# A change to a kernel

A Trainium2 kernel in Tile for eight cores. Each change is traced through the code before it is run; then its result is given, and at the end why.

## The inputs

From the reference program:

~~~python
D_MODEL = 1024
BATCH = 1
SEQ = 1024
DEPTH = 2
HEAD_DIM = 64
SWA_HEADS = 8
SWA_KV_HEADS = 2
SWA_WINDOW = 128
SWA_BLOCK = SWA_WINDOW
RWKV_HEADS = 8
RWKV_DIM = RWKV_HEADS * HEAD_DIM
RWKV_W_LORA = 64
RWKV_A_LORA = 64
RWKV_G_LORA = 128
RWKV_GN_EPS = 64e-5
NSA_HEADS = 16
NSA_KV_HEADS = 4
CMP_LEN = 32
CMP_STRIDE = 16
CMP_HIDDEN = 256
SEL_LEN = 64
N_SEL = 8
NSA_WINDOW = 256
NSA_QBLOCK = 64
N_BRANCH = 3
D_FF = 2816
CONV_WIDTH = 3
NORM_EPS = 1e-6
N_EVEN = (DEPTH + 1) // 2
N_ODD = DEPTH // 2
SWA_Q_COLS = SWA_HEADS * HEAD_DIM
SWA_KV_COLS = SWA_KV_HEADS * HEAD_DIM
SWA_COLS = SWA_Q_COLS + 2 * SWA_KV_COLS
RWKV_SPLITS = (RWKV_DIM, RWKV_DIM, RWKV_DIM, RWKV_W_LORA, RWKV_A_LORA, RWKV_G_LORA)
RWKV_COLS = sum(RWKV_SPLITS)
HY_COLS = SWA_COLS + RWKV_COLS
HY_OUT = SWA_Q_COLS + RWKV_DIM
NSA_KV_COLS = NSA_KV_HEADS * HEAD_DIM
NSA_SPLITS = (NSA_HEADS * HEAD_DIM,) + (NSA_KV_COLS,) * 6 + (NSA_HEADS * N_BRANCH,)
NSA_COLS = sum(NSA_SPLITS)
~~~

The reference program's inputs, by name, type and shape, before any split over the cores:

~~~text
x: bfloat16 [1, 1024, 1024]
mix_pre_g: bfloat16 [2, 1024]
mix_post_g: bfloat16 [2, 1024]
ffn_pre_g: bfloat16 [2, 1024]
ffn_post_g: bfloat16 [2, 1024]
hy_w_in: bfloat16 [1, 1024, 2560]
hy_w_out: bfloat16 [1, 1024, 1024]
swa_sinks: bfloat16 [1, 8]
rwkv_mu: bfloat16 [1, 1792]
rwkv_w0: bfloat16 [1, 512]
rwkv_w2: bfloat16 [1, 64, 512]
rwkv_a0: bfloat16 [1, 512]
rwkv_a2: bfloat16 [1, 64, 512]
rwkv_g2: bfloat16 [1, 128, 512]
rwkv_k_k: bfloat16 [1, 512]
rwkv_k_a: bfloat16 [1, 512]
rwkv_r_k: bfloat16 [1, 8, 64]
rwkv_ln_g: bfloat16 [1, 512]
rwkv_ln_b: bfloat16 [1, 512]
nsa_w_in: bfloat16 [1, 1024, 2608]
nsa_w_out: bfloat16 [1, 1024, 1024]
nsa_cmp_pos_k: bfloat16 [1, 32, 64]
nsa_cmp_w1_k: bfloat16 [1, 32, 64, 256]
nsa_cmp_w2_k: bfloat16 [1, 256, 64]
nsa_cmp_pos_v: bfloat16 [1, 32, 64]
nsa_cmp_w1_v: bfloat16 [1, 32, 64, 256]
nsa_cmp_w2_v: bfloat16 [1, 256, 64]
ffn_w_up: bfloat16 [2, 1024, 5632]
ffn_conv_w: bfloat16 [2, 3, 2816]
ffn_conv_b: bfloat16 [2, 2816]
ffn_w_down: bfloat16 [2, 2816, 1024]
~~~

## The kernel

This version passes the check below. Parts that the changes do not touch are left out, as marked.

~~~python
import contextlib
import numpy as np
import ml_dtypes
from concourse import mybir
import concourse.bass as bass
from concourse.kernels.custom_comms import mesh
BF = mybir.dt.bfloat16
F32 = mybir.dt.float32
I32 = mybir.dt.int32
ACT = mybir.ActivationFunctionType
ALU = mybir.AluOpType
AX = mybir.AxisListType.X
# ... lines 13 to 18 left out
def _bf(a):
    return np.asarray(a, np.float32).astype(ml_dtypes.bfloat16)
def _tables():
    t = {}
    t["ident"] = _bf(np.eye(128))
    t["identf"] = np.eye(128, dtype=np.float32)
# ... lines 25 to 28 left out
    swa = np.zeros((8, 128, 2, 256), np.float32)
# ... lines 30 to 33 left out
    t["swa"] = _bf(swa.reshape(8, 128, 512))
    s = np.arange(128)[:, None]
    u = np.arange(128)[None, :]
    same = (s // 64) == (u // 64)
    strict = (same & (s < u)).astype(np.float32)
    incl = (same & (s <= u)).astype(np.float32)
    t["m1"] = _bf(np.concatenate([strict, incl, strict, incl], 1))
    t["mlow"] = _bf(np.tile((same & (s > u)).astype(np.float32), (1, 4)))
    sc = np.ones((128, 512), np.float32)
    sc[:, ::64] = 0
    t["scan"] = sc
    b2 = np.zeros((128, 2), np.float32)
# ... lines 46 to 51 stand in the diff
            s8[2 * qq + h, qq, 64 * h:64 * h + 64] = -1
    t["s8"] = s8.reshape(8, 512)
    pos = np.arange(1024)
    kc = np.zeros((64, 1024), np.float32)
    kc[1:4] = 256 * (pos // 256)
    kc[4:7] = pos % 256
    kc[32] = 1
    for j in range(16):
        kc[33 + j, 64 * j:64 * j + 64] = 1
    t["kcon"] = _bf(kc)
    kw = np.zeros((64, 1280), np.float32)
# ... lines 63 to 66 left out
    t["kwcon"] = _bf(kw)
    ce = np.arange(64) * 16 + 31
    kcc = np.zeros((64, 64), np.float32)
    kcc[1:4, :63] = (256 * (ce // 256))[:63]
    kcc[4:7, :63] = (ce % 256)[:63]
    t["kccon"] = _bf(kcc)
    qc = np.zeros((4, 64, 4, 4, 128), np.float32)
    for g in range(4):
        for r in range(4):
            sl = np.float32(2.0 ** (-8.0 * (4 * g + r + 1) / 16))
            s1 = np.float32(_bf(sl))
            s2 = np.float32(_bf(sl - s1))
            s3 = np.float32(_bf(sl - s1 - s2))
            for a, v in enumerate((s1, s2, s3)):
# ... lines 81 to 83 left out
    t["qcon"] = _bf(qc.reshape(4, 64, 2048))
    tri = np.zeros((2, 128, 256), np.float32)
    cm = np.zeros((2, 128, 4, 64), np.float32)
    fo = np.zeros((2, 128, 4, 16), np.float32)
    cb = np.zeros((2, 128, 4, 16), np.float32)
    lower = np.where(u <= s, 0.0, NEG)
    blk = np.arange(16)[None, :]
    for p in range(2):
        tri[p, :, 128 * p:128 * p + 128] = lower
        tri[p, :, 128 * p + 128:] = NEG
        for i in range(4):
# ... lines 95 to 98 left out
            f = np.zeros((128, 16))
# ... lines 100 to 116 left out
def kernel(tc, ins, outs):
    nc = tc.nc
    V, S, G, PE, SY = nc.vector, nc.scalar, nc.gpsimd, nc.tensor, nc.sync
# ... lines 120 to 123 left out
    with tc.sbuf_pool(name="st", bufs=1) as st, tc.sbuf_pool(name="w1", bufs=1) as wp, \
# ... lines 125 to 129 left out
        def PB(shape, dt=F32):
            phase["n"] += 1
            nb = phase["nb"]
            pool = phase["b"] if phase["n"] % (nb + 2) < nb else pb
            return pool.tile(shape, dt, tag="b", name="psb")
# ... lines 135 to 142 left out
        def load_const(n, dt, pre=None, parts=None):
            a = tabs[n]
            src = a[:, :] if pre is None else a[ds(pre, 1)].rearrange("o p f -> p (o f)")
            t = st.tile([src.shape[0], src.shape[1]], dt, name="c_" + n)
            SY.dma_start(out=t[:], in_=src)
            return t
        def mm(out, l, r, a=True, z=True):
            return PE.matmul(out, l, r, start=a, stop=z)
# ... lines 151 to 162 left out
        with tc.psum_pool(name="pwu", bufs=1) as pwu:
# ... lines 164 to 166 left out
        ident = load_const("ident", BF)
# ... lines 168 to 261 left out
        one = st.tile([128, 1], F32, name="one")
        V.memset(one[:], 1.0)
        loaded = [S.preload_act_table_set("natural_log_exp_and_others")]
        def rsqrt(v, n):
            ti = tp.tile([128, 8], I32, name="rs_i")
# ... lines 267 to 285 left out
        def order(inst, dep):
            tc.add_manual_dep(inst.ins, dep.ins.name,
                              mybir.DependencyInfo(mybir.DependencyClass.NoSync, mybir.DependencyReason.DATA),
                              reason="table order")
# ... lines 290 to 293 left out
        def act(out, src, func, **kw):
            i = S.activation(out, src, func, **kw)
            if loaded[0] is not None:
                order(i, loaded[0])
            return i
        def inv_rms(src, bias, scale=1.0 / 1024):
# ... lines 300 to 303 left out
        def prep(g, src=None, after=None):
            src = x if src is None else src
            ss = tp.tile([128, 2], F32, name="ssA")
            halves(ss, lambda n: H(src, n), after=after)
            A = tp.tile([128, 1], F32, name="sA")
            V.tensor_tensor(out=A[:], in0=ss[:, 0:1], in1=ss[:, 1:2], op=ALU.add)
            xg = tp.tile([128, 1024], BF, name="xg", tag="xg", bufs=1)
            for n in range(2):
                (V if src is not x else G).tensor_tensor(out=H(xg, n), in0=H(src, n), in1=H(g, n), op=ALU.mult)
            return A, xg
        evac, vevac = [], []
        def spread(srcs, nwarm, pw=None):
            mine = tp.tile([128, 8, 128], BF, name="mine", bufs=1)
            with tc.psum_pool(name="pt", bufs=4) as ptp, contextlib.ExitStack() as es:
                for c in range(4):
                    pt = ptp.tile([128, 2, 128], F32, name="pt")
                    for k in range(2):
                        for j, (t, dg) in enumerate(srcs):
                            mm(pt[:, k, :], t[:, 256 * c + 128 * k:256 * c + 128 * k + 128], dg[:],
                               j == 0, j == len(srcs) - 1)
                    if c % 2 == 0:
                        vevac.append(V.tensor_copy(mine[:, 2 * c:2 * c + 2], pt[:]))
                    else:
                        evac.append(S.activation(mine[:, 2 * c:2 * c + 2], pt[:], ACT.Copy))
                if pw is None:
                    pw = es.enter_context(tc.psum_pool(name="pw", bufs=1)).tile([128, 512], F32, name="pw")
                for _ in range(nwarm):
                    mm(pw[:, 0:256], ident[:], mine[:, 0:2, :])
            hT = [wp.tile([128, 8, 2, 128], BF, tag="hT%d" % c, name="hT%d" % c) for c in range(4)]
            with tc.collective(replica_groups=GROUPS, shared_outs=[t[:] for t in hT], sems=4) as cc:
                incs = [cc.remote_dma_broadcast_einops(hT[c][:], mine[:, 2 * c:2 * c + 2], remote_sem=cc.sems[c],
                                                       repeat="R p k t -> S p R k t") for c in range(4)]
                for c in range(4):
                    cc.wait_inc(cc.sems[c], incs[c], acquire=[hT[c][:]])
            return hT
        lastdg = [None]
        def diag(r, r2=None):
            dg = tp.tile([128, 128], BF, name="dg")
            if r2 is None:
                V.tensor_scalar(out=dg[:], in0=ident[:], scalar1=r[:], scalar2=None, op0=ALU.mult)
            else:
                lastdg[0] = V.tensor_scalar(out=dg[:], in0=ident[:], scalar1=r[:], scalar2=r2[:], op0=ALU.mult, op1=ALU.mult)
            return dg
        def gather_first(pre):
            A, xg = pre
            r, ri = inv_rms(A[:], eps[:])
            table("exp_and_others", ri)
            return spread([(xg, diag(r))], 26), ri, evac[-1]
        lastmm = [None]
        HALVES = ((0, 512), (512, 1024))
        PIECES = ((0, 512), (512, 768), (768, 1024))
        def out_proj(pm, lhs, w):
# ... lines 356 to 362 stand in the diff
            h = tp.tile([128, 2], F32, name="q_h")
            with contextlib.ExitStack() as es:
                if g_next is not None:
                    A, xg = pre
                    mgg = tp.tile([128, 1024], BF, name="mgg", tag="b2k", bufs=4)
                    sb = tp.tile([128, np_], F32, name="sb")
                    sc = tp.tile([128, np_], F32, name="sc")
# ... lines 370 to 376 stand in the diff
                    src = pm[a // 512][:, a % 512:a % 512 + b - a]
                    junk = tp.tile([128, 512], BF, name="junk")
                    S.activation(junk[:, 0:b - a], src, ACT.Square, accum_out=ss[:, j:j + 1])
                    V.tensor_tensor(out=mg[:, a:b], in0=src, in1=g_post[:, a:b], op=ALU.mult)
                    if j == 0 and np_ == 2:
                        V.tensor_scalar(out=h[:, 1:2], in0=ss[:, 0:1], scalar1=1.0 / 1024, scalar2=1e-6,
                                        op0=ALU.mult, op1=ALU.add)
                    if j == 1 and np_ == 3:
                        V.tensor_tensor(out=h[:, 0:1], in0=ss[:, 0:1], in1=ss[:, 1:2], op=ALU.add)
                        V.tensor_scalar(out=h[:, 1:2], in0=h[:, 0:1], scalar1=1.0 / 1024, scalar2=1e-6,
                                        op0=ALU.mult, op1=ALU.add)
                    if j == np_ - 1:
                        r1, ri = inv_rms(ss[:, j:j + 1], h[:, 1:2])
                    if g_next is None:
                        continue
                    junk = tp.tile([128, 512], BF, name="junk")
                    S.activation(junk[:, 0:b - a], mg[:, a:b], ACT.Square, accum_out=sc[:, j:j + 1])
                    jk = tp.tile([128, 512], BF, name="junkv")
                    V.scalar_tensor_tensor(out=jk[:, 0:b - a], in0=mg[:, a:b], scalar=2.0, in1=x[:, a:b], op0=ALU.mult,
                                           op1=ALU.mult, accum_out=sb[:, j:j + 1])
                    gm = (G if j == np_ - 2 else V).tensor_tensor(out=mgg[:, a:b], in0=mg[:, a:b], in1=g_next[:, a:b], op=ALU.mult)
                if g_next is None:
                    return mg, r1
                t = tp.tile([128, 6], F32, name="q_t")
                b0, c0 = sb[:, 0:1], sc[:, 0:1]
                if np_ == 3:
                    V.tensor_tensor(out=t[:, 0:1], in0=b0, in1=sb[:, 1:2], op=ALU.add)
                    V.tensor_tensor(out=t[:, 1:2], in0=c0, in1=sc[:, 1:2], op=ALU.add)
                    b0, c0 = t[:, 0:1], t[:, 1:2]
                V.tensor_scalar(out=t[:, 2:3], in0=r1[:], scalar1=1.0 / 1024, scalar2=None, op0=ALU.mult)
                V.tensor_tensor(out=t[:, 3:4], in0=b0, in1=sb[:, j:j + 1], op=ALU.add)
                V.tensor_scalar(out=t[:, 4:5], in0=sc[:, j:j + 1], scalar1=c0, scalar2=r1[:], op0=ALU.add, op1=ALU.mult)
                tl = V.tensor_tensor(out=t[:, 5:6], in0=t[:, 4:5], in1=t[:, 3:4], op=ALU.add)
                order(gm, tl)
                r2, ri = inv_rms(t[:, 5:6], Ab[:], scale=t[:, 2:3])
                d2 = tp.tile([128, 128], BF, name="dg")
                S.activation(d2[:], ident[:], ACT.Copy, scale=r2[:])
                d12 = diag(r2, r1)
                hT = spread([(xg, d2), (mgg, d12)], 14, pw)
            if func is not None:
                table(func, evac[-1])
            for n in range(2):
                u = V.scalar_tensor_tensor(out=H(x, n), in0=H(mg, n), scalar=r1[:], in1=H(x, n), op0=ALU.mult, op1=ALU.add)
                order(u, vevac[-1])
            return hT
        def fl(t):
            return t[:].rearrange("p a b -> p (a b)")
        def proj(ps, w, c0, m, hT, part=None):
# ... lines 425 to 429 left out
        def proj2(w, hT, c0, c1, m=128):
# ... lines 431 to 435 left out
        def layer0(hT):
            stage = contextlib.ExitStack()
            with tc.sbuf_pool(name="l0", bufs=1) as L, tc.sbuf_pool(name="l0t", bufs=2) as lt, stage:
# ... lines 439 to 441 left out
                def T(shape, name, dt=BF):
                    return L.tile(shape, dt, name=name, tag=TAGS.get(name, name))
                def project(c0):
                    p_ = PD([128, 2, 512])
# ... lines 446 to 501 left out
                prt = PB([128, 128])
                PE.transpose(prt[0:8, :], rn, identf[:])
                rnT = T([8, 128], "rnT", F32)
                V.tensor_copy(rnT[:], prt[0:8, :])
                prn = PB([128, 512])
# ... lines 507 to 511 left out
                G.tensor_scalar(out=avn[:], in0=tha[:], scalar1=-0.5, scalar2=-0.5, op0=ALU.mult, op1=ALU.add)
# ... lines 513 to 515 left out
                G.memset(EP[:, :, 0:1], 1.0)
                S.activation(EP[:, :, 1:65], v8(Lc), ACT.Exp)
                EN = T([128, 512], "EN")
                S.activation(EN[:], Lc[:], ACT.Exp, scale=-1.0)
                EC = T([128, 8], "EC", F32)
                S.activation(EC[:], v8(Lc)[:, :, 63], ACT.Exp)
                ECj = T([64, 2, 8], "ECj", F32)
                G.tensor_copy(ECj[:, 0, :], EC[0:64, :])
                G.tensor_copy(ECj[:, 1, :], EC[64:128, :])
# ... lines 525 to 535 left out
                V.tensor_scalar(out=kp[:], in0=avn[:], scalar1=nka[:, 0:1], scalar2=oka[:, 0:1], op0=ALU.mult, op1=ALU.add)
# ... lines 537 to 540 left out
                vT = shifted(ps_v, 1, "vT")
                ps_qk = project(256)
                qT = T([64, 1024], "qT")
                S.activation(qT[:], fl(ps_qk)[0:64, :], ACT.Copy, scale=0.125)
                kT = T([64, 1152], "kT")
                G.memset(kT[:, 0:128], 0.0)
                S.activation(kT[:, 128:1152], fl(ps_qk)[64:128, :], ACT.Copy)
                ps_g = project(512)
                Vt = T([128, 8, 128], "Vt")
# ... lines 550 to 555 stand in the diff
                stage.enter_context(psum(6, 0))
                AMa, AMk, AMr, AMs = (T([128, 8, 128], n) for n in ("AMa", "AMk", "AMr", "AMs"))
                Ap = [T([128, 8, 128], "Apa"), T([128, 8, 128], "Apb")]
                ApT = [T([128, 8, 128], "ATa"), T([128, 8, 128], "ATb")]
                X = [T([128, 8, 128], "Xa"), T([128, 8, 128], "Xb")]
                Btok = T([128, 8, 64], "Btok")
                Ktok = T([128, 8, 64], "Ktok")
                mask = lambda t, o: t[:, 128 * o:128 * o + 128].unsqueeze(1).to_broadcast([128, 4, 128])
                def chunk(h, lhs, j, dst, m, eng):
                    hr = slice(64 * h, 64 * h + 64)
                    p_ = PB([128, 4, 128])
                    for q in range(4):
                        mm(p_[:, q, :], lhs[hr, 128 * q:128 * q + 128], AR[hr, q, j, :])
                    o = dst[:, 4 * h:4 * h + 4, :]
                    if eng is V:
                        V.tensor_tensor(out=o, in0=p_[:], in1=m, op=ALU.mult)
                    else:
                        S.activation(o, p_[:], ACT.Copy)
                        G.tensor_tensor(out=o, in0=o, in1=m, op=ALU.mult)
                for h in range(2):
                    hr = slice(64 * h, 64 * h + 64)
                    chunk(h, Bt, 0, AMa, mask(m1, 0), V)
                    psA = PB([128, 4, 128])
# ... lines 579 to 581 left out
                hq = lambda t, a: t[:, a:a + 4, :].rearrange("p q (h j) -> p h q j", h=2)
                tv = lambda t: t.rearrange("p (h q) j -> p h q j", h=2)
                ptk = PB([128, 4, 128], BF)
                for q in range(4):
                    PE.transpose(ptk[:, q, :], AR[:, q, 0, :], ident[:])
                V.tensor_copy(tv(X[0][:, :, 0:64]), hq(ptk, 0))
                for h in range(2):
# ... lines 589 to 595 stand in the diff
                    Bc = T([128, 512], "Bc")
                    Kc = T([128, 512], "Kc")
                    G.tensor_tensor(out=v8(Bc), in0=v8(Bt), in1=ecb, op=ALU.mult)
                    G.tensor_tensor(out=v8(Kc), in0=v8(Kt), in1=ecb, op=ALU.mult)
                    pt2 = PB([128, 8, 128], BF)
                    for q in range(4):
                        PE.transpose(pt2[:, q, :], Bc[:, 128 * q:128 * q + 128], ident[:])
                    for q in range(4):
                        PE.transpose(pt2[:, 4 + q, :], Kc[:, 128 * q:128 * q + 128], ident[:])
                    S.activation(tv(Btok), hq(pt2, 0), ACT.Copy)
                    S.activation(tv(Ktok), hq(pt2, 4), ACT.Copy)
                sg = {}
                def side_gate():
                    gl = gl_sh
                    ti_ = S.activation(gl[:], gl[:], ACT.Tanh, scale=0.5)
                    table("natural_log_exp_and_others", ti_)
                    G.tensor_scalar(out=gl[:], in0=gl[:], scalar1=0.5, scalar2=0.5, op0=ALU.mult, op1=ALU.add)
                    sg["g"] = gl
                gt = T([128, 8, 64], "gt")
                bon = T([128, 2, 4], "bon", F32)
                def side_bonus():
                    pg = PB([128, 8, 64])
                    for i in range(8):
                        mm(pg[:, i, :], sg["g"][:, 128 * i:128 * i + 128], g2[:])
                    S.activation(gt[:], pg[:], ACT.Copy)
                    rkk = T([128, 512], "rkk")
                    G.tensor_tensor(out=rkk[:], in0=kp[:], in1=r[:], op=ALU.mult)
                    pbo = PB([128, 4, 2])
# ... lines 624 to 634 stand in the diff
                    for h in range(2):
                        px = PB([128, 4, 128])
                        for q in range(4):
                            ti = 4 * h + q
                            mm(px[:, q, :], ident[:], X[xi][:, ti, :], True, False)
                            mm(px[:, q, :], at[:, ti, :], X[xi][:, ti, :], False, True)
                        if h == 0:
                            V.tensor_copy(X[1 - xi][:, 0:4, :], px[:])
                        else:
                            S.activation(X[1 - xi][:, 4:8, :], px[:], ACT.Copy)
                        if st_i < 5:
                            pT = PB([128, 4, 128])
                            for q in range(4):
                                ti = 4 * h + q
                                mm(pT[:, q, :], Ap[st_i % 2][:, ti, :], at[:, ti, :])
                            S.activation(ApT[(st_i + 1) % 2][:, 4 * h:4 * h + 4, :], pT[:], ACT.Copy)
                        if st_i < 4:
                            pA = PB([128, 4, 128])
                            for q in range(4):
                                ti = 4 * h + q
                                mm(pA[:, q, :], at[:, ti, :], Ap[st_i % 2][:, ti, :])
                            V.tensor_copy(Ap[(st_i + 1) % 2][:, 4 * h:4 * h + 4, :], pA[:])
                    xi = 1 - xi
                    if st_i in sides:
                        sides[st_i]()
# ... lines 660 to 681 stand in the diff
                        ti = 4 * h + q
                        mm(pr[:, q, :], X[:, ti, 0:64], AMr[:, ti, :], True, False)
                        mm(pr[:, q, :], ident[:, 64 * h:64 * h + 64], AR[:, q, 1, :], False, True)
                    S.activation(RT[:, 4 * h:4 * h + 4, :], pr[:], ACT.Copy)
                negm = T([128, 8], "negm", F32)
                sm = T([128, 8], "sm", F32)
                rec = T([128, 8], "rec", F32)
                Pm = T([128, 8, 256], "Pm")
                sw = {}
                def fill_s(i):
                    if i % 4 == 0:
                        sw["s"] = PD([128, 4, 256])
                    pS = sw["s"]
                    b = i % 4
                    mm(pS[:, b, :], qT[:, 128 * i:128 * i + 128], kT[:, 128 * i:128 * i + 256], True, False)
                    bo = 256 if i == 0 else 0
                    mm(pS[:, b, :], ident[:], swab[:, bo:bo + 256], False, True)
                    if i % 2:
                        n2 = negm[:, i - 1:i + 1]
                        V.reduce_max(n2, pS[:, b - 1:b + 1, :], axis=AX)
                        V.tensor_scalar(out=n2, in0=n2, scalar1=sink, scalar2=-1.0, op0=ALU.max, op1=ALU.mult)
                        for j in (i - 1, i):
                            act(Pm[:, j, :], pS[:, j % 4, :], ACT.Exp, bias=negm[:, j:j + 1], accum_out=sm[:, j:j + 1])
                def fill_sum():
                    es = T([128, 8], "es", F32)
                    act(es[:], negm[:], ACT.Exp, bias=sink)
                    V.tensor_tensor(out=sm[:], in0=sm[:], in1=es[:], op=ALU.add)
                    V.reciprocal(rec[:], sm[:])
                def fill_pt(a):
                    pT = PD([128, 8, 128], BF)
                    for b in range(4):
                        for e in range(2):
                            PE.transpose(pT[:, 2 * b + e, :], Pm[:, 4 * a + b, 128 * e:128 * e + 128], ident[:])
                    PT = lt.tile([128, 8, 128], BF, name="swaPT")
                    S.activation(PT[:], pT[:], ACT.Copy)
                    sw[a] = PT
                def fill_o(a):
                    pO = PD([128, 4, 64])
                    for b in range(4):
                        i = 4 * a + b
                        if i > 0:
                            mm(pO[:, b, :], sw[a][:, 2 * b, :], Vt[:, i - 1, 0:64], True, False)
                        mm(pO[:, b, :], sw[a][:, 2 * b + 1, :], Vt[:, i, 0:64], i == 0, True)
# ... lines 725 to 784 stand in the diff
                return pm
        def ffn_layer(f, hT):
            wu, cv, wd = f["wu"], f["cv"], f["wd"]
            recs = []
            for i in range(3):
                m = 128 if i < 2 else 96
                if i == 0:
                    pg, pv = proj2(wu, hT, 0, 352)
                else:
                    pg = PD([128, 2, 512])
                    proj(pg, wu, 128 * i, m, hT)
                c1 = tp.tile([128, 1024], F32, name="c1", tag="f4k")
                ev = S.activation(c1[0:m], fl(pg)[0:m], ACT.Identity, scale=cv[0:m, i, 2:3], bias=cv[0:m, i, 3:4])
                V.scalar_tensor_tensor(out=c1[0:m, 1:1024], in0=fl(pg)[0:m, 0:1023], scalar=cv[0:m, i, 1:2],
                                       in1=c1[0:m, 1:1024], op0=ALU.mult, op1=ALU.add)
                V.scalar_tensor_tensor(out=c1[0:m, 2:1024], in0=fl(pg)[0:m, 0:1022], scalar=cv[0:m, i, 0:1],
                                       in1=c1[0:m, 2:1024], op0=ALU.mult, op1=ALU.add)
                if i == 0:
                    first = ev
                ge = tp.tile([128, 1024], BF, name="ge", tag="b2k", bufs=4)
                gi = act(ge[0:m], c1[0:m], ACT.Gelu_apprx_tanh)
                if i > 0:
                    pv = PD([128, 2, 512])
                    proj(pv, wu, 352 + 128 * i, m, hT)
                ac = tp.tile([128, 8, 128], BF, name="ac", tag="b2k", bufs=4)
                V.tensor_tensor(out=ac[0:m].rearrange("p a b -> p (a b)"), in0=fl(pv)[0:m], in1=ge[0:m], op=ALU.mult)
                rc = tp.tile([128, 8, 128], BF, name="rc", tag="rc%d" % i, bufs=1)
# ... lines 812 to 814 left out
            pm = PM()
            def dn(i, kk, a, b):
                m = 128 if i < 2 else 96
                return mm(pm[a // 512][:, a % 512:a % 512 + b - a], recs[i][0:m, kk, :], wd[i][0:m, kk, a:b],
# ... lines 819 to 823 left out
            for a, b in HALVES:
                for kk in range(8):
                    lastmm[0] = last = dn(2, kk, a, b)
            return pm, last, first
        hT, ri, sent = gather_first(prep(g_mix_pre, xb))
        load_cols(sent)
        for d in (win(128, 640 + g4 * 64), win(192, 1792 + pid * 64), win(256, pid * 64), win(320, 512 + g4 * 64),
# ... lines 831 to 836 stand in the diff
        swab = load_const("swa", BF, pid)
        lng = row_bc(ins["rwkv_ln_g"][0][ds(pid * 64, 64)], 64, "lng", st)
        lnb = row_bc(ins["rwkv_ln_b"][0][ds(pid * 64, 64)], 64, "lnb", st)
        g_mix_post = grow("mix_post_g", 0)
        w_out = load_wout(ins["hy_w_out"][0], True)
        ffn = load_ffn(0)
        g_next = grow("ffn_pre_g", 0)
        pre = prep(g_next, after=ri)
        pm = layer0(hT)
        hT = cross(pm, g_mix_post, pre, g_next, "gelu_apprx_tanh_and_others")
        g_post = grow("ffn_post_g", 0)
        g_next = grow("mix_pre_g", 1)
        pre = prep(g_next)
        with psum(0, 3):
            pm, last, early = ffn_layer(ffn, hT)
# ... lines 852 to 857 left out
        sync_after(nd, last)
        for j, o in enumerate((1024, 1280, 1536, 2048, 1792, 2304)):
            SY.dma_start(out=nw[:, :, 256 + 64 * j:320 + 64 * j], in_=nsw[:, :, ds(o + gq * 64, 64)])
        SY.dma_start(out=nw[:, :, 640:652], in_=nsw[:, :, ds(2560 + gq * 12, 12)])
        with tc.sbuf_pool(name="l1", bufs=1) as L, tc.sbuf_pool(name="l1t", bufs=2) as np1:
            def T(shape, name, dt=BF):
                return L.tile(shape, dt, name=name)
            def LC(n, dt, pre=None, rows=None, dst=None):
                a = tabs[n]
                src = a[:, :] if pre is None else a[ds(pre, 1)].rearrange("o p f -> p (o f)")
                if dst is None:
                    t = T([src.shape[0], src.shape[1]], "c_" + n, dt)
                    dst = t[:]
                else:
                    t = None
                late(SY.dma_start(out=dst, in_=src))
# ... lines 874 to 877 left out
            Q = T([128, 4, 4, 128], "Q")
# ... lines 879 to 881 left out
            LC("qcon", BF, gq, dst=Q[64:128].rearrange("p a b c -> p (a b c)"))
            LC("kcon", BF, dst=ksT[64:128, :])
            LC("kwcon", BF, dst=kwT[64:128, :])
            LC("kccon", BF, dst=kcT[64:128, :])
# ... lines 886 to 896 left out
            w1s, w2s, poss = [], [], []
            for nm in ("k", "v"):
                w1 = T([128, 16, 256], "cw1" + nm)
                late(SY.dma_start(out=w1[:], in_=ins["nsa_cmp_w1_" + nm][0].rearrange("(m l) d f -> (l d) m f", l=2)))
                w2 = T([128, 2, 64], "cw2" + nm)
                late(SY.dma_start(out=w2[:], in_=ins["nsa_cmp_w2_" + nm][0].rearrange("(a p) d -> p a d", p=128)))
                po = T([128, 16], "cpo" + nm)
                pa = ins["nsa_cmp_pos_" + nm][0].rearrange("(m l) d -> l d m", l=2)
                for l in range(2):
                    late(SY.dma_start(out=po[64 * l:64 * l + 64, :], in_=pa[l]))
# ... lines 907 to 913 stand in the diff
                kc2 = [T([128, 1024], "kc2"), T([128, 1024], "vc2")]
                for a in range(2):
                    sr = fl(ps)[64 * a:64 * a + 64, :]
                    first = V.tensor_copy(kc2[a][0:64, :], sr)
                    S.activation(kc2[a][64:128, 0:1023], sr[:, 1:1024], ACT.Copy)
                g_mix_post = grow("mix_post_g", 1)
                with_dep = []
                g_next = grow("ffn_pre_g", 1)
                pre = prep(g_next)
# ... lines 923 to 927 left out
                S.activation(kwT[0:64, 256:1280], fl(ps2)[64:128, :], ACT.Copy)
                for m in range(2):
                    pq = PB([128, 512])
                    for k in range(8):
                        mm(pq[:], nw[:, k, 128 * m:128 * m + 128], hTd[k // 2][:, ds(par, 1), :, k % 2, :], k == 0, k == 7)
                    for e in range(2):
                        dst = Q[0:64, :, 2 * m + e, :]
                        src = pq[64 * e:64 * e + 64, :].rearrange("p (i t) -> p i t", i=4)
                        if e == 0:
# ... lines 937 to 950 stand in the diff
                        mx = np1.tile([128, 4], F32, name="wmx")
                        for r in range(4):
                            pS = PB([128, 384])
                            mm(pS[:], Q[:, i, r, :], kwT[:, ds(par * 128 + 256 * i, 384)], True, False)
                            mm(wide(pS[:]), ident[:], wide(wm[:]), False, True)
                            V.reduce_max(mx[:, r:r + 1], pS[:], axis=AX)
# ... lines 957 to 959 left out
                        ps_ = PB([1, 4, 128])
                        for r in range(4):
                            mm(ps_[:, r, :], nw_[:, r:r + 1], ident[:])
                        S.activation(Q[64:65, i], ps_[:], ACT.Copy)
                wins = win_steps()
                vcm = T([64, 64], "vcm")
                for a in range(2):
                    hd = T([128, 2, 63], "hd%d" % a)
                    ph = PB([128, 2, 63])
                    for fh in range(2):
                        for m in range(16):
                            if m % 8 == 0:
                                next(wins, None)
                            mm(ph[:, fh, :], w1s[a][:, m, 128 * fh:128 * fh + 128], kc2[a][:, 2 * m:2 * m + 993:16],
                               m == 0, m == 15)
                    for fh in range(2):
                        hdi = act(hd[:, fh, :], ph[:, fh, :], ACT.Gelu_apprx_tanh, bias=pbias[:, 2 * a + fh:2 * a + fh + 1])
                    po = PB([64, 64])
                    for fh in range(2):
                        if a == 0:
                            mm(po[:, 0:63], w2s[0][:, fh, :], hd[:, fh, :], fh == 0, fh == 1)
                        else:
                            mm(po[0:63, :], hd[:, fh, :], w2s[1][:, fh, :], fh == 0, fh == 1)
                    if a == 0:
                        V.tensor_copy(kcT[0:64, 0:63], po[:, 0:63])
                    else:
                        V.tensor_copy(vcm[0:63, :], po[0:63, :])
                pg = PB([128, 4, 12])
# ... lines 988 to 992 left out
                gti = act(gate[:], pg[:], ACT.Tanh, scale=0.5)
                order(gti, hdi)
                table("natural_log_exp_and_others", gti)
                V.tensor_scalar(out=gate[:], in0=gate[:], scalar1=0.5, scalar2=0.5, op0=ALU.mult, op1=ALU.add)
# ... lines 997 to 1016 left out
            with tc.psum_pool(name="ps", bufs=3) as psp, tc.psum_pool(name="pm", bufs=2) as pmp, \
                    tc.psum_pool(name="pi", bufs=1) as pip:
                bc = lambda a, n=64: a.unsqueeze(len(a.shape)).to_broadcast([*a.shape, n])
# ... lines 1020 to 1030 left out
                def cmp_scores(b):
                    pc = M([128, 2, 4, 64])
# ... lines 1033 to 1051 left out
                def cmp_select():
                    e4, sm, _ = cs[1]
# ... lines 1054 to 1080 left out
                def cmp_out(b):
                    _, _, pnb = cs[b]
# ... lines 1083 to 1093 left out
                def sel_max(i):
# ... lines 1095 to 1097 left out
                    for r in range(4):
                        for c in range(nc_):
                            n0 = 512 * c
                            w = min(512, nk - n0)
                            last = c == nc_ - 1
# ... lines 1103 to 1112 left out
                def soft_pv(i, kind):
                    nb = 3 if kind == 2 else 2 * (i + 1)
                    st_ = {}
# ... lines 1116 to 1135 left out
                    def product(b, P):
                        if b == 0:
                            st_["po"] = po = pb.tile([128, 4, 65], F32, tag="b", name="po")
                            mm(po[:].rearrange("p a b -> p (a b)"), zer[:, 0:128], zer[:, 0:260], True, False)
                        po = st_["po"]
# ... lines 1141 to 1199 left out
            pm = PM()
            orw = orv[:].rearrange("p (g w) a b -> p w g a b", w=2)
            out_proj(pm, lambda kk: orw[:, ds(par, 1), kk // 2, kk % 2, :], w_out)
            hT = cross(pm, g_mix_post, pre, g_next, "gelu_apprx_tanh_and_others")
        g_post = grow("ffn_post_g", 1)
        with psum(0, 3):
            pm, last, early = ffn_layer(ffn, hT)
# ... lines 1207 to 1221 left out
~~~

## The check

Each version is built for the chip and then run in the instruction-level simulator with its race detector on. The run must end, and the outputs must be finite and agree with the reference within bounds. A version can fail by a data race, a semaphore race, a deadlock, NaN or inf, wrong values, a read of memory that it has not written, or a refusal by the build. The simulator fills memory that was never written with NaN and refuses most reads of bytes that still belong to an earlier tile. Tile gives a tile its slot at its first write; tiles of one tag take their slots in the order in which the code first writes them, while other ready work may be reordered; a deadlock over slots is found when the kernel is built.

## Change 1, to the kernel above

~~~diff
--- before.py
+++ after.py
@@ -46,6 +46,9 @@
     b2[:64, 0] = 1
     b2[64:, 1] = 1
     t["b2"] = _bf(b2)
+    cen = np.zeros((128, 64), np.float32)
+    cen[64:] = np.eye(64) - 1.0 / 64
+    t["cen"] = _bf(cen)
     s8 = np.zeros((8, 4, 128), np.float32)
     for qq in range(4):
         for h in range(2):
@@ -356,7 +359,7 @@
             for a, b in PIECES:
                 for kk in range(8):
                     lastmm[0] = mm(pm[a // 512][:, a % 512:a % 512 + b - a], lhs(kk), w[:, kk, a:b], kk == 0, kk == 7)
-        def cross(pm, g_post, pre, g_next, func, PIECES=PIECES):
+        def cross(pm, g_post, pre, g_next, func, PIECES=PIECES, nwarm=12):
             mg = tp.tile([128, 1024], F32, name="mg", tag="f4k")
             np_ = len(PIECES)
             ss = tp.tile([128, np_], F32, name="ss")
@@ -370,7 +373,7 @@
                     Ab = tp.tile([128, 1], F32, name="q_A")
                     V.tensor_scalar(out=Ab[:], in0=A[:], scalar1=1.0 / 1024, scalar2=1e-6, op0=ALU.mult, op1=ALU.add)
                     pw = es.enter_context(tc.psum_pool(name="pw", bufs=1)).tile([128, 512], F32, name="pw")
-                    for _ in range(12):
+                    for _ in range(nwarm):
                         order(mm(pw[:], ident[:], xg[:, 0:512]), lastmm[0])
                 late = []
                 for j, (a, b) in enumerate(PIECES):
@@ -550,6 +553,11 @@
                 pv = PB([128, 8, 128], BF)
                 for i in range(8):
                     PE.transpose(pv[:, i, :], vT[:, 128 * i:128 * i + 128], ident[:])
+                Vc = T([128, 8, 64], "Vc")
+                pvc = PB([128, 8, 64])
+                for i in range(8):
+                    mm(pvc[:, i, :], vT[64:128, 128 * i:128 * i + 128], cen[64:128, :])
+                S.activation(Vc[:], pvc[:], ACT.Copy)
                 S.activation(Vt[:], pv[:], ACT.Copy)
                 gl_sh = shifted(ps_g, 3, "gl")
                 stage.close()
@@ -589,7 +597,7 @@
                     chunk(h, Kt, 0, AMk, mask(m1, 0), V)
                     psk = PB([128, 4, 64])
                     for q in range(4):
-                        mm(psk[:, q, :], AMk[:, 4 * h + q, :], Vt[:, 4 * h + q, 64:128])
+                        mm(psk[:, q, :], AMk[:, 4 * h + q, :], Vc[:, 4 * h + q, :])
                     S.activation(X[0][:, 4 * h:4 * h + 4, 64:128], psk[:], ACT.Copy)
                 def side_tok():
                     ecb = EC[:].unsqueeze(2).to_broadcast([128, 8, 64])
@@ -624,11 +632,26 @@
                     for q in range(4):
                         mm(pbo[:, q, :], rkk[:, 128 * q:128 * q + 128], b2r[:])
                     V.tensor_copy(bon[:].rearrange("p h q -> p q h"), pbo[:])
+                dE = T([64, 16, 64], "dE")
+                G1 = T([128, 8, 64], "G1")
+                G2 = T([128, 8, 64], "G2", F32)
+                def side_diag():
+                    G.tensor_tensor(out=dE[:], in0=ident[0:64, 0:64].unsqueeze(1).to_broadcast([64, 16, 64]),
+                                    in1=ECj[:].rearrange("p a b -> p (a b)").unsqueeze(2).to_broadcast([64, 16, 64]),
+                                    op=ALU.mult)
+                def side_affine():
+                    lb = lambda t: t[:].unsqueeze(1).to_broadcast([128, 8, 64])
+                    G.tensor_tensor(out=G1[:], in0=gt[:], in1=lb(lng), op=ALU.mult)
+                    G.tensor_tensor(out=G2[:], in0=Vt[:, :, 64:128],
+                                    in1=bon[:].rearrange("p a b -> p (a b)").unsqueeze(2).to_broadcast([128, 8, 64]),
+                                    op=ALU.mult)
+                    G.tensor_tensor(out=G2[:], in0=G2[:], in1=lb(lnb), op=ALU.add)
+                    G.tensor_tensor(out=G2[:], in0=G2[:], in1=gt[:], op=ALU.mult)
                 def side_incl(lhs, dst):
                     for h in range(2):
                         chunk(h, lhs, 1, dst, mask(m1, 1), S)
                 sides = {0: side_tok, 1: lambda: side_incl(Bt, AMr), 2: side_gate, 3: lambda: side_incl(Kt, AMs),
-                         4: side_bonus}
+                         4: lambda: (side_bonus(), side_diag()), 5: side_affine}
                 xi = 0
                 for st_i in range(6):
                     at = AMa if st_i == 0 else ApT[st_i % 2]
@@ -660,22 +683,45 @@
                 X = X[xi]
                 stage.close()
                 stage.enter_context(psum(2, 2))
-                MT = T([64, 2, 8, 64], "MT")
-                Nn = T([64, 2, 8, 64], "Nn")
-                for e in range(2):
-                    er = slice(64 * e, 64 * e + 64)
-                    pm = PB([64, 8, 64])
-                    pn = PB([64, 8, 64])
-                    for ti in range(8):
-                        mm(pm[:, ti, :], X[er, ti, 0:64], Btok[er, ti, :])
-                        mm(pn[:, ti, :], Btok[er, ti, :], X[er, ti, 64:128], True, False)
-                        mm(pn[:, ti, :], Ktok[er, ti, :], Vt[er, ti, 64:128], False, True)
-                    V.tensor_copy(MT[:, e], pm[:])
-                    S.activation(Nn[:, e], pn[:], ACT.Copy)
+                P1, P1T, P2T, N1, Pc, Nc, Se, So = (T([64, 8, 64], n) for n in
+                                                    ("P1", "P1T", "P2T", "N1", "Pc", "Nc", "Se", "So"))
                 RT = T([64, 8, 128], "RT")
                 O = T([128, 8, 128], "O")
-                Sst = T([64, 17, 64], "Sst")
-                V.memset(Sst[:, 0, :], 0.0)
+                V.memset(Se[:, 0, :], 0.0)
+                e0, e1 = slice(0, 64), slice(64, 128)
+                i64 = ident[0:64, 0:64]
+                def trans(dst, er, e, flip, eng=V):
+                    p_ = PB([64, 8, 64])
+                    for ti in range(8):
+                        l, r_ = X[er, ti, 0:64], Btok[er, ti, :]
+                        mm(p_[:, ti, :], *((r_, l) if flip else (l, r_)))
+                    V.tensor_tensor(out=dst[:], in0=p_[:], in1=dE[:, e:16:2, :], op=ALU.add)
+                def inflow(p_, er, ti, last):
+                    mm(p_[:, ti, :], Btok[er, ti, :], X[er, ti, 64:128], True, False)
+                    mm(p_[:, ti, :], Ktok[er, ti, :], Vc[er, ti, :], False, last)
+                def pair():
+                    pc = PB([64, 8, 64])
+                    for ti in range(7):
+                        mm(pc[:, ti, :], P1[:, ti, :], P2T[:, ti, :])
+                    V.tensor_copy(Pc[:, 0:7], pc[:, 0:7])
+                    pn = PB([64, 8, 64])
+                    for ti in range(7):
+                        inflow(pn, e1, ti, False)
+                        mm(pn[:, ti, :], P2T[:, ti, :], N1[:, ti, :], False, True)
+                    S.activation(Nc[:, 0:7], pn[:, 0:7], ACT.Copy)
+                    G.tensor_copy(Se[:, 1, :], Nc[:, 0, :])
+                def step(j):
+                    pc = PB([64, 64])
+                    mm(pc[:], i64, Nc[:, j, :], True, False)
+                    mm(pc[:], Pc[:, j, :], Se[:, j, :], False, True)
+                    V.tensor_copy(Se[:, j + 1, :], pc[:])
+                def odd(h):
+                    po = PB([64, 4, 64])
+                    for q in range(4):
+                        ti = 4 * h + q
+                        mm(po[:, q, :], i64, N1[:, ti, :], True, False)
+                        mm(po[:, q, :], P1T[:, ti, :], Se[:, ti, :], False, True)
+                    S.activation(So[:, 4 * h:4 * h + 4], po[:], ACT.Copy)
                 def fill_rt(h):
                     pr = PB([64, 4, 128])
                     for q in range(4):
@@ -725,60 +771,63 @@
                     V.tensor_tensor(out=O[:, 4 * a:4 * a + 4, 0:64], in0=pO[:],
                                     in1=rec[:, 4 * a:4 * a + 4].unsqueeze(2).to_broadcast([128, 4, 64]), op=ALU.mult)
                 def out_half(h):
+                    hs = slice(4 * h, 4 * h + 4)
                     py = PB([128, 4, 64])
                     for q in range(4):
                         ti = 4 * h + q
                         mm(py[:, q, :], AMr[:, ti, :], X[:, ti, 64:128], True, False)
-                        mm(py[:, q, :], AMs[:, ti, :], Vt[:, ti, 64:128], False, False)
-                        for e in range(2):
-                            mm(py[64 * e:64 * e + 64, q, :], RT[:, ti, 64 * e:64 * e + 64], Sst[:, 2 * ti + e, :],
-                               False, True)
-                    bc = lambda a: a.unsqueeze(2).to_broadcast([128, 4, 64])
-                    lb = lambda t: t[:].unsqueeze(1).to_broadcast([128, 4, 64])
-                    mean = lt.tile([128, 4], F32, name="mean")
-                    V.reduce_sum(mean[:], py[:], axis=AX)
-                    V.tensor_scalar(out=mean[:], in0=mean[:], scalar1=1.0 / 64, scalar2=None, op0=ALU.mult)
-                    yc = lt.tile([128, 4, 64], F32, name="yc")
-                    V.tensor_tensor(out=yc[:], in0=py[:], in1=bc(mean[:]), op=ALU.subtract)
+                        mm(py[:, q, :], AMs[:, ti, :], Vc[:, ti, :], False, False)
+                        for e, st_ in enumerate((Se, So)):
+                            mm(py[64 * e:64 * e + 64, q, :], RT[:, ti, 64 * e:64 * e + 64], st_[:, ti, :], False, True)
                     ysq = lt.tile([128, 4, 64], F32, name="ysq")
-                    S.activation(ysq[:], yc[:], ACT.Square)
+                    S.activation(ysq[:], py[:], ACT.Square)
                     var = lt.tile([128, 4], F32, name="var")
                     V.reduce_sum(var[:], ysq[:], axis=AX)
                     act(var[:], var[:], ACT.Ln, scale=1.0 / 64, bias=geps[:])
-                    last = act(var[:], var[:], ACT.Exp, scale=-0.5)
-                    vb = lt.tile([128, 4, 64], F32, name="vb")
-                    G.tensor_tensor(out=vb[:], in0=Vt[:, 4 * h:4 * h + 4, 64:128], in1=bc(bon[:, h, :]), op=ALU.mult)
-                    G.tensor_tensor(out=vb[:], in0=vb[:], in1=lb(lnb), op=ALU.add)
-                    V.tensor_tensor(out=yc[:], in0=yc[:], in1=lb(lng), op=ALU.mult)
-                    V.tensor_tensor(out=yc[:], in0=yc[:], in1=bc(var[:]), op=ALU.mult)
-                    V.tensor_tensor(out=yc[:], in0=yc[:], in1=vb[:], op=ALU.add)
-                    V.tensor_tensor(out=O[:, 4 * h:4 * h + 4, 64:128], in0=yc[:], in1=gt[:, 4 * h:4 * h + 4, :], op=ALU.mult)
-                    return last
-                fills = {0: lambda: fill_s(0), 1: lambda: fill_s(1), 2: lambda: fill_rt(0), 3: lambda: fill_s(2),
-                         4: lambda: fill_s(3), 5: lambda: fill_s(4), 6: lambda: fill_s(5), 7: lambda: out_half(0),
-                         8: lambda: fill_s(6), 9: lambda: fill_s(7), 10: lambda: fill_rt(1), 11: lambda: fill_pt(0),
-                         12: fill_sum, 13: lambda: fill_pt(1), 14: lambda: fill_o(0)}
-                for n in range(15):
-                    ti, e = n // 2, n % 2
-                    pc = PB([64, 64])
-                    mm(pc[:], ident[0:64, 0:64], Nn[:, e, ti, :], True, False)
-                    mm(pc[:], MT[:, e, ti, :], Sst[:, n, :], False, True)
-                    V.scalar_tensor_tensor(out=Sst[:, n + 1, :], in0=Sst[:, n, :],
-                                           scalar=ECj[:, ti // 4, 2 * (ti % 4) + e:2 * (ti % 4) + e + 1],
-                                           in1=pc[:], op0=ALU.mult, op1=ALU.add)
-                    fills[n]()
+                    act(var[:], var[:], ACT.Exp, scale=-0.5)
+                    yc = lt.tile([128, 4, 64], F32, name="yc")
+                    V.tensor_tensor(out=yc[:], in0=py[:], in1=G1[:, hs], op=ALU.mult)
+                    V.tensor_tensor(out=yc[:], in0=yc[:], in1=var[:].unsqueeze(2).to_broadcast([128, 4, 64]), op=ALU.mult)
+                    V.tensor_tensor(out=O[:, hs, 64:128], in0=yc[:], in1=G2[:, hs], op=ALU.add)
+                os_ = tp.tile([128, 8, 128], BF, name="os_", tag="b2k", bufs=4)
+                def send_half(h):
+                    pt = PB([128, 4, 128], BF)
+                    for i in range(4):
+                        PE.transpose(pt[:, i, :], O[:, 4 * h + i, :], ident[:])
+                    if h == 0:
+                        S.activation(os_[:, 0:4], pt[:], ACT.Copy)
+                    else:
+                        V.tensor_copy(os_[:, 4:8], pt[:])
+                trans(P1, e0, 0, True)
+                pn = PB([64, 8, 64])
+                for ti in range(8):
+                    inflow(pn, e0, ti, True)
+                S.activation(N1[:], pn[:], ACT.Copy)
+                trans(P2T, e1, 1, False)
+                fill_s(0)
+                fill_s(1)
+                pair()
+                trans(P1T, e0, 0, False)
+                fill_rt(0)
+                for j, f in enumerate((lambda: fill_s(2), lambda: fill_s(3), lambda: fill_s(4),
+                                       lambda: (fill_s(5), odd(0)), lambda: fill_rt(1), lambda: out_half(0))):
+                    step(j + 1)
+                    f()
+                odd(1)
+                fill_s(6)
+                fill_s(7)
                 out_half(1)
+                fill_pt(0)
+                fill_sum()
+                fill_o(0)
+                send_half(0)
+                fill_pt(1)
                 fill_o(1)
-                pt = PB([128, 8, 128], BF)
+                send_half(1)
                 warm = PD([128, 512])
-                for i in range(8):
-                    PE.transpose(pt[:, i, :], O[:, i, :], ident[:])
-                os_ = tp.tile([128, 8, 128], BF, name="os_", tag="b2k", bufs=4)
-                V.tensor_copy(os_[:, 0:4], pt[:, 0:4])
-                S.activation(os_[:, 4:8], pt[:, 4:8], ACT.Copy)
-                orc = tp.tile([128, 8, 128], BF, name="orc", tag="b2k", bufs=4)
                 for _ in range(8):
                     mm(warm[:], ident[:], os_[:, 0:4])
+                orc = tp.tile([128, 8, 128], BF, name="orc", tag="b2k", bufs=4)
                 mesh.tile_mesh_alltoall_device(tc, orc[:], os_[:], replica_groups=GROUPS)
                 pm = PM()
                 out_proj(pm, lambda kk: orc[:, kk, :], w_out)
@@ -831,6 +880,7 @@
                   SY.dma_start(out=w_in[:, :, 512:640], in_=hw[:, :, 2432:2560])):
             sync_after(d, sent)
         m1 = load_const("m1", BF)
+        cen = load_const("cen", BF)
         mlow = load_const("mlow", BF)
         g2 = st.tile([128, 64], BF, name="g2")
         SY.dma_start(out=g2[:], in_=ins["rwkv_g2"][0][:, ds(pid * 64, 64)])
@@ -907,7 +957,18 @@
                 w1s.append(w1)
                 w2s.append(w2)
                 poss.append(po)
-            hT = cross(pm, g_post, pre, g_next, "gelu_apprx_tanh_and_others", HALVES)
+            pbias = T([128, 4], "pbias", F32)
+            with tc.psum_pool(name="pbi", bufs=1) as pbi:
+                pp_ = pbi.tile([128, 4], F32, name="pp")
+                for a in range(2):
+                    for fh in range(2):
+                        for m in range(16):
+                            last = mm(pp_[:, 2 * a + fh:2 * a + fh + 1], w1s[a][:, m, 128 * fh:128 * fh + 128],
+                                      poss[a][:, m:m + 1], m == 0, m == 15)
+                            order(last, lastmm[0])
+                lastmm[0] = last
+                hT = cross(pm, g_post, pre, g_next, "gelu_apprx_tanh_and_others", HALVES, 6)
+                order(V.tensor_copy(pbias[:], pp_[:]), vevac[-1])
             hTd = [t[:].rearrange("p (i w) k t -> p w i k t", w=2) for t in hT]
             with psum(2, 2):
                 ps, ps2 = proj2(nw, hT, 256, 384)
@@ -937,14 +998,6 @@
                             V.tensor_scalar(out=dst, in0=src, scalar1=0.125, scalar2=None, op0=ALU.mult)
                         else:
                             S.activation(dst, src, ACT.Copy, scale=0.125)
-                pbias = T([128, 4], "pbias", F32)
-                pp_ = PB([128, 4])
-                for a in range(2):
-                    for fh in range(2):
-                        for m in range(16):
-                            mm(pp_[:, 2 * a + fh:2 * a + fh + 1], w1s[a][:, m, 128 * fh:128 * fh + 128], poss[a][:, m:m + 1],
-                               m == 0, m == 15)
-                V.tensor_copy(pbias[:], pp_[:])
                 wide = lambda t: t.rearrange("p (a b) -> p a b", b=128)[:, 0:3:2, :]
                 def win_steps():
                     for i in range(4):
~~~

### Trace

**Step 1. Inventory, in diff order.**
- `_tables`: a new table `cen`, 128x64, with rows 64-127 holding eye − 1/64.
- `cross`: the warm-up count becomes the parameter `nwarm=12`.
- After `pv`: `Vc` [128,8,64], filled through a PB tile `pvc`.
- `psk`: the moving operand becomes `Vc`.
- Sides: `dE`, `G1`, `G2`, `side_diag`, `side_affine`; side 4 becomes a pair and side 5 is new.
- Scan: `MT`, `Nn`, `Sst` are replaced by `P1, P1T, P2T, N1, Pc, Nc, Se, So` and `trans`, `inflow`, `pair`, `step`, `odd`.
- `out_half`: no mean subtraction; uses `Vc`, `Se/So`, `G1`, `G2`.
- Tail: a new issue order; `os_` is filled in halves by `send_half`.
- `cen = load_const(...)` is added beside `m1`.
- Layer 1: the `pbias` matmuls move ahead of `cross`, into a pool `pbi`; the old block is removed.

**Step 2. `cen` and `Vc`.** The lines are `mm(pvc[:, i, :], vT[64:128, 128 * i:...], cen[64:128, :])`. Both operands start at partition 64 with K=64, M=128, N=64. `pvc` is 8·64·4 = 2048 bytes, one bank. `Vt[:, i, 64:128]` is the transpose of those same vT rows, so `Vc` is v minus its mean over the head dimension. `cen` is loaded before `pm = layer0(hT)` runs. `pv` and `pvc` are live together; `pvc` does not need `pv` released, and ScalarE drains `pvc` first, then `pv`. All eight products use the same rows.

**Step 3. May the mean be dropped?** Every term of y is linear in v: `psk`, hence `X[...,64:128]`, then `inflow`, `Se/So`, and the `AMs` product. Every one of these reads now has `Vc`. The bonus keeps `Vt`. The old result was (yc·lng·var + Vt·bon + lnb)·gt. The new one is py·G1·var + G2 with G1 = gt·lng and G2 = (Vt·bon + lnb)·gt. They agree algebraically.

**Step 4. Sides.** `side_bonus` writes `gt` and `bon` at st_i=4 and `side_affine` reads them at 5; the loop covers 0..5. All GpSimd operands are in SBUF. `dE` flat index 8h+2q+e equals 2·ti+e, since ti=4h+q; `dE[:, e:16:2, :]` therefore yields [64,8,64] indexed by ti. This matches the removed `ECj[:, ti // 4, 2 * (ti % 4) + e]`. In `trans`, VectorE has one PSUM input and one SBUF input, which is legal.

**Step 5. Scan algebra.** Let A_e be the transition and N_e the inflow of half e. With flip False, `trans` gives XᵀBtok + D = A_eᵀ; with True it gives A_e. So P1=A_0, P1T=A_0ᵀ, P2T=A_1ᵀ. Pc = P1ᵀ·P2T = (A_1A_0)ᵀ, and as stationary operand it applies A_1A_0. Nc = N_1 + A_1·N_0.

First trip: Se[0]=0, and Se[1]=Nc[0] by GpSimd. `step(1)` writes Se[2] from Se[1]; `step(4)` writes Se[5]; `step(6)` writes Se[7]. `odd(0)` follows `step(4)` and needs Se[0..3]; `odd(1)` follows `step(6)` and needs Se[4..7]. Pc[7] and Nc[7] are never written and never read. The indices close.

**Step 6. Row groups in each new PSUM bank.** Each tile occupies one bank. Which array rows write into it?
- `trans`: one `er` for all eight ti, so one row position.
- The `N1` tile: `inflow(pn, e0, ti, True)` only, rows 0-63.
- `pc` in `pair`, `step`, `odd`: all operands are 64-partition tiles starting at 0, so rows 0-63.
- `out_half`: K=128 products followed by K=64 at rows 0-63. The row sets overlap.
- `pn` in `pair`: `inflow(pn, e1, ti, False)` takes `Btok[er...]`, `X[er...]`, `Ktok[er...]`, `Vc[er...]` at partitions 64-127. Then `mm(pn[:, ti, :], P2T[:, ti, :], N1[:, ti, :], False, True)` takes partitions 0-63.

At ti=0 the positions into `pn` run 64, 64, 0. At ti=3 the pattern repeats, starting right after a row-0 product. At ti=6 the last product is at row 0. The outputs are on partitions 0-63 in every case, so the bank and both quadrants are shared.

**Step 7. Does anything order those writes?** The question is whether the rows-64 product can still be writing when the rows-0 product writes. The Trainium skill's PSUM page says different row tiles cannot access one PSUM bank at the same time, that software must synchronise them, and that violations raise a collision or silently give wrong sums. Its TensorE page says that tiles on distinct row groups run concurrently, starting about 4 ns apart. MATMULs do start and complete in order, but concurrent streaming makes the writes overlap in time.

The builder's dependence between two TensorE instructions is queue order only, which does not cover different row tiles. `P2T` and `N1` come from VectorE and ScalarE, so PE waits for them at most once; those waits concern the inputs, not the preceding `inflow`. From ti=1 on, both inputs are already complete and nothing stands between the two positions. The removed code kept `pm` and `pn` separate per `e`, so no bank there saw both row halves. This suspicion stays open as a real bank conflict.

**Step 8. Slots and the tail.** PD order is scores 0-3, scores 4-7, `fill_pt(0)`, `fill_o(0)`, `fill_pt(1)`, `fill_o(1)`, `warm`. Each reader precedes the request that reuses its slot, for example `fill_s(3)` before `fill_pt(0)`. PB tiles are drained by the function that writes them. `os_` halves 0:4 and 4:8 are both written before the all-to-all; the warm-up reads 0:4 after `send_half(0)`. `fill_sum` precedes `fill_o`, so `rec` exists. No cycle is visible.

**Step 9. `pbias` move.** `w1s` and `poss` DMAs are issued before the new matmuls. The body of `late` is left out. Four column groups run one after the other in `pp_`; a later start clears bits, not data, and each earlier group is finished. All use K=128. If `PM` sits in the two-bank `pb`, as its survival past the phase pools suggests, the banks are 2+1 (`pbi`)+1 (`pw`)+4 (`pt`) = 8. The copy into `pbias` follows the last matmul by data and `vevac[-1]` by order; `hdi` reads it later. The `order` edges of the move point from later work to earlier work, so no loop is likely.

**Step 10. Space.** The new tiles add roughly 8 KiB net of those removed; the total and `TAGS` are in omitted lines, so no sum is possible.

**Step 11. Weighing.** Algebra, indices, first writes and slots hold. The fault found is in `pair`: accumulation into one bank from row position 64 and then 0 with no wait between, seven times, on every schedule. The expected failure is a PSUM bank conflict reported as a race. Uncertainty remains over whether the detector treats an in-order accumulation this way; space is a lesser risk.

Verdict before the run: it fails with a data race (chance of passing: 30 in 100).

### Result

The version failed with a data race.

~~~text
concourse.bass_interp.WorkerRaceCondition: Worker process crashed during simulation: 1 (exit code 1), 2 (exit code 1), 3 (exit code 1), 4 (exit code 1), 5 (exit code 1), 6 (exit code 1), 7 (exit code 1), 8 (exit code 1)
Worker 1 raised bass_rust.PsumBankConflict: PSUM bank conflict (core 0): PE WRITE(psb_992) and the earlier PE WRITE(psb_992) both use PSUM bank 2, partitions 0-31, and nothing orders them: the earlier instruction is PE instruction #889 and engine PE is only synchronized with PE instructions through #845. PSUM collision: two Tensor Engine matmuls from different row tiles (stationary operands at SBUF partitions 64 and 0, tiling mode 64x64) write the same PSUM bank quadrant (partitions 0-63 and 0-63) without ordering. The PE array runs different row tiles of one tiling mode concurrently; on trn2  [cut]
Prior Instruction I-994 :  PE Matmult out=[dt.float32@psb_992_set:[[512, 64], [1, 64]]] in=[dt.bfloat16@Vc_522_set+32768:[[512, 64], [1, 64]], dt.bfloat16@Ktok_556_set+32768:[[512, 64], [1, 64]]] start_tensor_calc=False stop_tensor_calc=False tile_size=(64, 64) tile_position=(64, 0) ldweights=False  layer=timed_kernel
Current Instruction I-995 :  PE Matmult out=[dt.float32@psb_992_set:[[512, 64], [1, 64]]] in=[dt.bfloat16@N1_923_set:[[512, 64], [1, 64]], dt.bfloat16@P2T_922_set:[[512, 64], [1, 64]]] start_tensor_calc=False stop_tensor_calc=True tile_size=(64, 64) tile_position=(0, 0) ldweights=False  layer=timed_kernel
Prior Instruction Traceback:
File "kernel.py", line 895, in kernel
pm = layer0(hT)
File "kernel.py", line 809, in layer0
pair()
File "kernel.py", line 709, in pair
inflow(pn, e1, ti, False)
File "kernel.py", line 701, in inflow
mm(p_[:, ti, :], Ktok[er, ti, :], Vc[er, ti, :], Fa
~~~

## Trying a fix

Steps 6 and 7 found this fault. The message matches `pair`: I-994 is the `Ktok`/`Vc` product of `inflow` at tile_position (64, 0), I-995 the `P2T`/`N1` product at (0, 0), both into psb_992, bank 2. PE #889 lies beyond #845, the last one synchronized.

~~~diff
--- before.py
+++ after.py
@@ -707,7 +707,10 @@
                     pn = PB([64, 8, 64])
                     for ti in range(7):
-                        inflow(pn, e1, ti, False)
-                        mm(pn[:, ti, :], P2T[:, ti, :], N1[:, ti, :], False, True)
+                        inflow(pn, e1, ti, True)
                     S.activation(Nc[:, 0:7], pn[:, 0:7], ACT.Copy)
+                    pm_ = PB([64, 8, 64])
+                    for ti in range(7):
+                        mm(pm_[:, ti, :], P2T[:, ti, :], N1[:, ti, :])
+                    V.tensor_tensor(out=Nc[:, 0:7], in0=pm_[:, 0:7], in1=Nc[:, 0:7], op=ALU.add)
                     G.tensor_copy(Se[:, 1, :], Nc[:, 0, :])
                 def step(j):
~~~

Each PSUM tile now sees one row position: `pn` rows 64-127, `pm_` rows 0-63. VectorE adds one PSUM input to `Nc` in SBUF. No SBUF tile is added; one more one-bank PB request shifts the rotation, and its reader follows at once. `Nc` gains one bfloat16 rounding of the inflow. The build had passed before, but the remaining layers and the accuracy of the bfloat16 decay in `dE` were never reached, so a hidden second fault is the main risk. Chance of passing: 82 in 100.

The patched version passed the check.

The run confirms that the patch cures the fault: `pn` keeps rows 64-127, `pm_` takes rows 0-63, and the race is gone with values in bounds; the patched version was not run on a chip. It gives up summing both halves in PSUM.

## Why change 1 failed

The deciding rule is in the Trainium skill's PSUM page: different row tiles may not write one bank quadrant at the same time, and software has to keep them apart. The message shows that TensorE queue order does not count as doing so. Before the change, the Python loop over `e` opened a new `pn` for each half.

A chip would be expected to fail too: the PSUM page measured error 1004 at four or more fp32 columns per matmul, and here there are 64.

The trace in hindsight. Steps 6 and 7 decided it, with the right cause. Step 11's seven crossings count one direction; six returns from 0 to 64 lie between the trips.

Step 10's figure is false: "roughly 8 KiB net of those removed". Added are 14,464 bytes per partition (`cen` 128 included). Removed are `MT`, `Nn`, `Sst` (6,272) and the two-buffered `vb` and `mean` (2,080), so net 6,112, before padding and any sharing through `TAGS`.

Two details are also wrong, without effect on the verdict. Step 6 lists `odd` under `pc` and calls every operand a 64-partition tile; the tile of `odd` is `po`, and `i64` is a slice of the 128-partition `ident`. Step 8 says that PB tiles are drained by the function that writes them, but `inflow` fills the `pn` of `N1` and the body of `layer0` copies it out.

Step 9's eight banks rest on a guess about the unprinted `PM`, and step 10 on the omitted `TAGS`.

The simulator started, so space and slots passed the build. The doubt whether in-order accumulation escapes the detector is settled: it does not. The patched version keeps the algebra and the `pbias` move.

To carry over. When a matmul is added to a PSUM bank, whether it accumulates or writes other columns, compare the SBUF start partitions of its operands with those of the other matmuls into that bank quadrant. Different row tiles of one tiling mode that write one bank quadrant need, for example, a real wait, an explicit drain or separate banks, because TensorE queue order does not separate their writes.
